# A change to a kernel

A Trainium2 kernel in Tile for eight cores. Each change is traced through the code before it is run; then its result is given, and at the end why.

## The inputs

From the reference program:

~~~python
D_MODEL = 2048
BATCH = 1
SEQ = 512
DEPTH = 2
NORM_EPS = 1e-6
BLOCK = 128
LRU_WIDTH = 1024
LRU_BLOCKS = 8
LRU_BLOCK_DIM = LRU_WIDTH // LRU_BLOCKS
CONV_WIDTH = 4
LRU_C = 8.0
SWA_Q_HEADS = 16
SWA_KV_HEADS = 2
SWA_HEAD_DIM = 64
SWA_GROUP = SWA_Q_HEADS // SWA_KV_HEADS
SWA_WIDTH = SWA_Q_HEADS * SWA_HEAD_DIM
SWA_KV_WIDTH = SWA_KV_HEADS * SWA_HEAD_DIM
WINDOW = 128
EVEN_SPLITS = [LRU_WIDTH, LRU_WIDTH, SWA_WIDTH, SWA_KV_WIDTH, SWA_KV_WIDTH, SWA_WIDTH]
EVEN_IN = sum(EVEN_SPLITS)
EVEN_MIX = LRU_WIDTH + SWA_WIDTH
MLA_HEADS = 8
MLA_Q_RANK = 768
MLA_KV_RANK = 512
MLA_NOPE = 128
MLA_ROPE = 64
MLA_V = 128
MLA_WIDTH = MLA_HEADS * MLA_V
ROPE_THETA = 10000.0
DIFF_HEADS = 8
DIFF_QK = 64
DIFF_V = 2 * DIFF_QK
DIFF_QK_WIDTH = DIFF_HEADS * 2 * DIFF_QK
DIFF_WIDTH = DIFF_HEADS * DIFF_V
DIFF_LAYER_IDX = 1
DIFF_LAMBDA_INIT = 0.8 - 0.6 * math.exp(-0.3 * DIFF_LAYER_IDX)
ODD_IN = sum(ODD_SPLITS)
ODD_MIX = MLA_WIDTH + DIFF_WIDTH
~~~

The reference program's inputs, by name, type and shape, before any split over the cores:

~~~text
x: bfloat16 [1, 512, 2048]
norm_gains: bfloat16 [2, 2048]
final_norm_gain: bfloat16 [2048]
l0_w_in: bfloat16 [2048, 4352]
l0_conv_w: bfloat16 [4, 1024]
l0_conv_b: bfloat16 [1024]
l0_gate_x_w: bfloat16 [8, 128, 128]
l0_gate_x_b: bfloat16 [8, 128]
l0_gate_a_w: bfloat16 [8, 128, 128]
l0_gate_a_b: bfloat16 [8, 128]
l0_lru_lambda: bfloat16 [1024]
l0_sinks: bfloat16 [16]
l0_w_out: bfloat16 [2048, 2048]
l1_w_in: bfloat16 [2048, 6464]
l1_q_norm: bfloat16 [768]
l1_w_uq: bfloat16 [768, 1536]
l1_kv_norm: bfloat16 [512]
l1_w_ukv: bfloat16 [512, 2048]
l1_lambda_q1: bfloat16 [64]
l1_lambda_k1: bfloat16 [64]
l1_lambda_q2: bfloat16 [64]
l1_lambda_k2: bfloat16 [64]
l1_subln: bfloat16 [128]
l1_w_out: bfloat16 [2048, 2048]
~~~

## The kernel

This version passes the check below. Parts that the changes do not touch are left out, as marked.

~~~python
import math
import ml_dtypes
import numpy as np
import concourse.bass as bass
from concourse import mybir
from concourse.replica_groups import get_cc_xor_peer_info
AL = mybir.AluOpType
AF = mybir.ActivationFunctionType
AX = mybir.AxisListType
BF = mybir.dt.bfloat16
F16 = mybir.dt.float16
F32 = mybir.dt.float32
I32 = mybir.dt.int32
ALLC = ("core_a", "core_b", "hbm")
LAMBDA_INIT = 0.8 - 0.6 * math.exp(-0.3)
NEG = -1e9
def input_shard_spec():
    return {
        "final_norm_gain": (ALLC,),
        "l0_conv_w": (None, ALLC),
        "l0_conv_b": (ALLC,),
        "l0_gate_x_w": (ALLC, None, None),
# ... lines 23 to 34 left out
def _consts():
# ... lines 36 to 48 left out
    for r in range(8):
        for p in range(8):
# ... lines 51 to 54 left out
            for half in (0, 64):
                sel[row, half + d] = 1.0
                if d < 32:
                    sel[row, 128 + half + d + 32] = 1.0
                else:
                    sel[row, 128 + half + d - 32] = -1.0
        sel[12 * r + 8, 256] = sel[12 * r + 9, 256] = 1.0
        sel[12 * r + 10, 257] = sel[12 * r + 11, 257] = 1.0
    return cb, csq, tk, sel.astype(np.float16)
def kernel(tc, ins, outs):
# ... lines 65 to 70 left out
    sel_d = nc.inline_tensor(sel_np, name="sel_d")
    pid = nc.sync.partition_id()
    pidg = pid // 4
    groups = [list(range(8))]
    with tc.sbuf_pool(name="sb", bufs=1) as sb, tc.psum_pool(name="ps", bufs=1) as ps:
        def TB(shape, dt, name):
            return sb.tile(shape, dt, name=name)
        p0c = tc.sbuf_pool(name="p0", bufs=1)
        p0 = p0c.__enter__()
        def T0(shape, dt, name):
            return p0.tile(shape, dt, name=name)
        def PA(name, dt=F32):
            return ps.tile([128, 512], dt, name=name, tag="A", bufs=4)
        def PS(name, dt=F32):
            return ps.tile([128, 512 if dt == F32 else 1024], dt, name=name, tag="S", bufs=2)
        def PT(name, dt=F32):
            return ps.tile([128, 512 if dt == F32 else 1024], dt, name=name, tag="T", bufs=2)
# ... lines 88 to 97 left out
        identb = cb[:, 0:128]
        xn = T0([128, 4, 2048], BF, "xn")
        wx = T0([128, 16, 128], BF, "wx")
        wq = T0([128, 16, 128], BF, "wq")
        wkv = T0([128, 16, 128], BF, "wkv")
        def ldx(j):
            nc.sync.dma_start(xn[:, :, 256 * j:256 * j + 256], x_d[:, :, 256 * j:256 * j + 256])
        for j in range(4):
            ldx(j)
        nc.sync.dma_start(wx[:, 0:8, :], w0[:, 0:8, bass.ds(pid * 128, 128)])
        for j in range(4, 8):
            ldx(j)
        nc.sync.dma_start(wx[:, 8:16, :], w0[:, 8:16, bass.ds(pid * 128, 128)])
        nc.sync.dma_start(wkv[:, :, 0:64], w0[:, :, bass.ds(pidg * 64 + 3072, 64)])
        nc.sync.dma_start(wkv[:, :, 64:128], w0[:, :, bass.ds(pidg * 64 + 3200, 64)])
        nc.sync.dma_start(wq[:], w0[:, :, bass.ds(pid * 128 + 2048, 128)])
        nc.gpsimd.dma_start(prm[16:20, :], ins["l0_conv_w"][:])
        nc.gpsimd.dma_start(prm[20:21, :], ins["l0_conv_b"][None, :])
        nc.gpsimd.dma_start(prm[21:22, :], ins["l0_gate_x_b"][:])
        nc.gpsimd.dma_start(prm[22:23, :], ins["l0_gate_a_b"][:])
        nc.gpsimd.dma_start(prm[24:25, :], ins["l1_subln"][None, :])
        wgx = TB([128, 128], BF, "wgx")
        wga = TB([128, 128], BF, "wga")
        nc.gpsimd.dma_start(wgx[:], ins["l0_gate_x_w"][0])
        nc.gpsimd.dma_start(wga[:], ins["l0_gate_a_w"][0])
        rows = TB([1, 1024], BF, "rows")
        nc.gpsimd.dma_start(rows[0:1, 160:162], ins["l0_sinks"][None, :])
        wlg = T0([128, 16, 128], BF, "wlg")
        nc.sync.dma_start(wlg[:], w0[:, :, bass.ds(pid * 128 + 1024, 128)])
        wsg = T0([128, 16, 128], BF, "wsg")
        nc.sync.dma_start(wsg[:], w0[:, :, bass.ds(pid * 128 + 3328, 128)])
        nc.sync.dma_start(rows[0:1, 0:96], ins["l1_q_norm"][None, :])
        nc.sync.dma_start(rows[0:1, 96:160], ins["l1_kv_norm"][None, :])
        nc.sync.dma_start(rows[0:1, 256:512], ins["final_norm_gain"][None, :])
        for i, n in enumerate(("l1_lambda_q1", "l1_lambda_k1", "l1_lambda_q2", "l1_lambda_k2")):
            nc.sync.dma_start(rows[0:1, 512 + 64 * i:576 + 64 * i], ins[n][None, :])
        xo = T0([128, 4, 256], BF, "xo")
        nc.sync.dma_start(xo[:], x_d[:, :, bass.ds(pid * 256, 256)])
        g1r = TB([2, 128], BF, "g1r")
        nc.sync.dma_start(g1r[:], ins["norm_gains"][1].rearrange("(r c) -> r c", c=128)[bass.ds(pid * 2, 2), :])
        wo0 = T0([128, 16, 256], BF, "wo0")
        nc.sync.dma_start(wo0[:], ins["l0_w_out"][:].rearrange("(k p) c -> p k c", p=128))
        wlat = TB([128, 16, 168], BF, "wlat")
        nc.sync.dma_start(wlat[:, :, 0:96], w1[:, :, bass.ds(pid * 96, 96)])
        nc.sync.dma_start(wlat[:, :, 96:160], w1[:, :, bass.ds(pid * 64 + 768, 64)])
        nc.sync.dma_start(wlat[:, :, 160:168], w1[:, :, bass.ds(pid * 8 + 1280, 8)])
        wl1 = {n: sb.tile([128, 16, 128], BF, name="w_" + n) for n in ("dq", "dk", "dv", "mg", "dg")}
        wl1_off = {"dq": 2368, "dk": 3392, "dv": 4416, "mg": 1344, "dg": 5440}
        wuq = TB([128, 6, 256], BF, "wuq")
        wukv = TB([128, 4, 256], BF, "wukv")
        wo1 = TB([128, 16, 256], BF, "wo1")
        sel = TB([96, 258], F16, "sel")
        def gated(dst, src, after):
            if after is not None:
                idx = tuple([slice(0, 1)] + [0] * (len(dst.shape) - 2) + [slice(0, 1)])
                nc.gpsimd.tensor_copy(dst[idx], after)
            nc.sync.dma_start(dst, src)
        def load_w1(n, after):
            gated(wl1[n][:], w1[:, :, bass.ds(pid * 128 + wl1_off[n], 128)], after)
        load_w1("dq", None)
        load_w1("dk", None)
        ya_all = TB([128, 8, 512], F16, "ya_all")
        yb_all = TB([128, 8, 512], F16, "yb_all")
        hxf = [TB([128, 4128], F16, "hx0"), TB([128, 4128], F16, "hx1")]
        hx = [h[:, 0:4096].rearrange("p (r f) -> p r f", r=8) for h in hxf]
        ssq_all = TB([8, 512], F32, "ssq_all")
        gq = TB([128, 6, 512], F16, "gq")
        gkv = TB([128, 4, 512], F16, "gkv")
        g3 = TB([96, 512], F16, "g3")
        yd_all = ya_all
        rcv = [hxf[t // 2][:, 2064 * (t % 2):2064 * (t % 2) + 2064].bitcast(F32).rearrange("p (r f) -> p r f", r=8) for t in range(4)]
        for h in hxf:
            nc.gpsimd.memset(h[:, 4096:4128], 0.0)
        identh = TB([128, 128], F16, "identh")
        onesf = TB([128, 128], F32, "onesf")
        onesb = TB([128, 128], BF, "onesb")
        mhalf = TB([128, 4], F32, "mhalf")
        p1_box = []
        def rsq(v, n, name, scale):
            vv = sb.tile([128, n], F32, name=name + "_v")
            nc.vector.tensor_scalar(vv[:], v, scale, 1e-6, op0=AL.mult, op1=AL.add)
            y = sb.tile([128, n], F32, name=name + "_y")
            nc.gpsimd.tensor_tensor(y[:], vv[:], mhalf[:, 0:n], op=AL.pow)
            return y
        def split_cols(col, name):
            hl = sb.tile([128, 2, 4], BF, name=name + "_hl")
            nc.gpsimd.tensor_copy(hl[:, 0, :], col)
            nc.gpsimd.tensor_tensor(hl[:, 1, :], col, hl[:, 0, :], op=AL.subtract)
            return hl
        def bcast_cols(hl, name):
            p = PT(name + "_p")
            for t in range(4):
                for e in range(2):
                    nc.tensor.matmul(p[:, 128 * t:128 * t + 128], lhsT=hl[:, e, t:t + 1].to_broadcast([128, 128]), rhs=identb, start=(e == 0), stop=(e == 1))
            r = (p1_box[0] if p1_box else sb).tile([128, 512], F32, name=name)
            nc.scalar.copy(r[:], p[:])
            return r
        with tc.manual_schedule(engines={mybir.EngineType.PE, mybir.EngineType.Pool}), tc.collective(
            replica_groups=groups,
            shared_outs=[t[:] for t in (ya_all, yb_all, hxf[0], hxf[1], ssq_all, gq, gkv, g3)],
            sems=20,
        ) as cc:
            sems = iter(cc.sems)
            def allgather(dst, src, pattern, **sizes):
                s = next(sems)
                inc = cc.remote_dma_broadcast_einops(dst, src, remote_sem=s, repeat=pattern, sizes=sizes or None)
                cc.wait_inc(s, inc, acquire=[dst])
            queue = []
            def push(cost, fn):
                queue.append((cost, fn))
            def fill(n):
                while queue and (n > 0 or queue[0][0] == 0):
                    c, fn = queue.pop(0)
                    fn()
                    n -= c
            def drain():
                fill(10 ** 6)
            def mm_t(dst, w, kt, rhs, st, sp):
                nc.tensor.matmul(dst[:], lhsT=w[:, kt, :], rhs=rhs, start=st, stop=sp)
            epsc = TB([128, 1], F32, "epsc")
            nc.vector.memset(epsc[:], 1e-6)
            nc.gpsimd.memset(mhalf[:], -0.5)
            nc.vector.memset(onesf[:], 1.0)
            nc.vector.memset(onesb[:], 1.0)
            nc.vector.tensor_copy(identh[:], identb)
            g0p = PT("g0p", BF)
            nc.tensor.transpose(g0p[:, 0:16], prm[0:16, :], identb[0:16, 0:16])
            g0c = TB([128, 16], F32, "g0c")
            nc.vector.tensor_copy(g0c[:], g0p[:, 0:16])
            hT = T0([128, 16, 512], BF, "hT")
            pzx = PA("pzx")
            ssq0 = TB([128, 4, 3], F32, "ssq0")
            sqj = T0([128, 1024], BF, "sqj")
            sqv = T0([128, 1024], BF, "sqv")
            sp4 = TB([128, 2], F32, "sp4")
            nc.scalar.activation(sp4[:, 0:1], lamc[:], AF.Softplus, scale=-1.0)
            nc.scalar.activation(sqj[:, 0:1], sp4[:, 0:1], AF.Sqrt)
            nc.vector.tensor_scalar(sp4[:, 1:2], sp4[:, 0:1], -4.0, None, op0=AL.mult)
            nc.vector.tensor_scalar(sp4[:, 0:1], sp4[:, 0:1], 4.0, None, op0=AL.mult)
            def xtr(j):
                tp = PS("tp", BF)
                for m in range(2):
                    for t in range(4):
                        c0 = 256 * j + 128 * m
                        nc.tensor.transpose(tp[:, 512 * m + 128 * t:512 * m + 128 * t + 128], xn[:, t, c0:c0 + 128], identb)
                for m in range(2):
                    kt = 2 * j + m
                    nc.vector.tensor_scalar(hT[:, kt, :], tp[:, 512 * m:512 * m + 512], g0c[:, kt:kt + 1], None, op0=AL.mult)
                if j in (3, 5, 7):
                    c0, c1 = {3: (0, 1024), 5: (1024, 1536), 7: (1536, 2048)}[j]
                    for t in range(4):
                        if j != 5 and t == 3:
                            nc.vector.tensor_tensor_reduce(out=sqv[:, 0:c1 - c0], in0=xn[:, t, c0:c1], in1=xn[:, t, c0:c1], scale=1.0, scalar=0.0,
                                                           op0=AL.mult, op1=AL.add, accum_out=ssq0[:, t, j // 2 - 1:j // 2])
                        else:
                            nc.scalar.activation(sqj[:, 0:c1 - c0], xn[:, t, c0:c1], AF.Square, accum_out=ssq0[:, t, j // 2 - 1:j // 2])
            def zx(kt):
                mm_t(pzx, wx, kt, hT[:, kt, :], kt == 0, kt == 15)
            for j in range(4):
                xtr(j)
            kz = T0([128, 2, 512], F16, "kz")
            nc.gpsimd.memset(kz[:], 0.0)
            vz = T0([128, 4, 2, 128], F16, "vz")
# ... lines 261 to 296 left out
            for t in range(4):
                for k4 in range(4):
                    def f(t=t, k4=k4):
                        for kt in range(4 * k4, 4 * k4 + 4):
                            nc.tensor.matmul(pzkv[:, 128 * t:128 * t + 128], lhsT=hT[:, kt, 128 * t:128 * t + 128], rhs=wkv[:, kt, :], start=(kt == 0), stop=(kt == 15))
                    push(1, f)
            kk = T0([128, 4, 128], F16, "kk")
            def kv_out():
                zkv = pzkv[:].rearrange("p (t c) -> p t c", t=4)
                r0b = r0[:].unsqueeze(2).to_broadcast([128, 4, 64])
                nc.vector.tensor_tensor(kk[:, :, 0:64], zkv[:, :, 0:64], r0b, op=AL.mult)
                nc.vector.tensor_tensor(vz[:, :, 0, 0:64], zkv[:, :, 64:128], r0b, op=AL.mult)
                nc.gpsimd.tensor_copy(kk[:, :, 64:128], kk[:, :, 0:64])
                nc.gpsimd.tensor_copy(vz[:, :, 1, 64:128], vz[:, :, 0, 0:64])
            push(0, kv_out)
            def k_tr():
                ktp = PT("ktp", F16)
                for t in range(4):
                    nc.tensor.transpose(ktp[:, 128 * t:128 * t + 128], kk[:, t, :], identh[:])
                nc.scalar.copy(kz[0:64, 0, :], ktp[0:64, 0:512])
                nc.vector.tensor_copy(kz[64:128, 1, :], ktp[64:128, 0:512])
            fill(7)
            rb0 = bcast_cols(split_cols(r0[:], "rb0"), "rb0")
            nc.vector.tensor_tensor(xin[:, 3:515], pzx[:], rb0[:], op=AL.mult)
            nc.scalar.activation(sqj[:, 0:1], rb0[:, 0:1], AF.Tanh)
            qT = T0([128, 512], F16, "qT")
            for kt in range(16):
                push(1, lambda kt=kt: mm_t(pzq, wq, kt, hT[:, kt, :], kt == 0, kt == 15))
                if kt == 5:
                    push(1, k_tr)
            push(0, lambda: nc.vector.scalar_tensor_tensor(qT[:], pzq[:], 0.125, rb0[:], op0=AL.mult, op1=AL.mult))
            fill(7)
            pcv = PT("pcv")
            for i in range(4):
                nc.tensor.matmul(pcv[:], lhsT=cdg[:, i, :], rhs=xin[:, i:i + 512], start=(i == 0), stop=(i == 3))
            xc = T0([128, 512], F16, "xc")
            nc.scalar.activation(xc[:], pcv[:], AF.Identity, bias=prc[:, 20:21])
            fill(5)
            pgi, pgr = PA("pgi"), PA("pgr")
            nc.tensor.matmul(pgr[:], lhsT=wga[:], rhs=xc[:], start=True, stop=True)
# ... lines 337 to 358 left out
            for kt in range(16):
                push(1, lambda kt=kt: mm_t(pzl, wlg, kt, hT[:, kt, :], kt == 0, kt == 15))
            def ya_out():
                nc.vector.tensor_tensor(gl[:], pzl[:], rb0[:], op=AL.mult)
                nc.scalar.activation(tl[:], gl[:], AF.Tanh, scale=0.5)
                nc.vector.scalar_tensor_tensor(gl[:], tl[:], 1.0, gl[:], op0=AL.add, op1=AL.mult)
                nc.vector.scalar_tensor_tensor(ya[:], hh[:], 0.5, gl[:], op0=AL.mult, op1=AL.mult)
                allgather(ya_all[:], ya[:], "R p f -> S p R f")
            push(0, ya_out)
            for kt in range(16):
                push(1, lambda kt=kt: mm_t(pzs, wsg, kt, hT[:, kt, :], kt == 0, kt == 15))
            gs, ts_ = lt, tr
            def gs_out():
                nc.vector.tensor_tensor(gs[:], pzs[:], rb0[:], op=AL.mult)
                nc.scalar.activation(ts_[:], gs[:], AF.Tanh, scale=0.5)
                nc.vector.scalar_tensor_tensor(gs[:], ts_[:], 1.0, gs[:], op0=AL.add, op1=AL.mult)
            push(0, gs_out)
            pw = T0([128, 4, 2, 256], F16, "pw")
            pwT = T0([128, 4, 4, 128], F16, "pwT")
            st4 = TB([128, 4, 12], F32, "st4")
            def swa_sc(n):
                sc = PS("sc")
                lo = 0 if n else 128
                for h in range(2):
                    nc.tensor.matmul(sc[:, 256 * h + lo:256 * h + 256], lhsT=identb, rhs=cb[:, 128 + lo:384], start=True, stop=False)
# ... lines 384 to 397 left out
            def swa_tr(n):
                tpp = PT("tpp", F16)
                lo = 0 if n else 128
                for h in range(2):
                    for b in range(lo // 128, 2):
                        nc.tensor.transpose(tpp[:, 256 * h + 128 * b:256 * h + 128 * b + 128], pw[:, n, h, 128 * b:128 * b + 128], identh[:])
                if n:
                    nc.scalar.copy(pwT[:, n, :, :].rearrange("p a b -> p (a b)"), tpp[:, 0:512])
                else:
                    for h in range(2):
                        nc.vector.tensor_copy(pwT[:, n, 2 * h + 1, :], tpp[:, 256 * h + 128:256 * h + 256])
            def swa_pv(n):
                todo = [(h, b) for h in range(2) for b in range(0 if n else 1, 2)]
                for i, (h, b) in enumerate(todo):
                    nc.tensor.matmul(po[:, 128 * n:128 * n + 128], lhsT=vz[:, n - 1 + b, h, :], rhs=pwT[:, n, 2 * h + b, :], start=(i == 0), stop=(i == len(todo) - 1))
            px = {}
            def px_res(m):
                px[m] = PA("px%d" % m)
                for t in range(4):
                    nc.tensor.matmul(px[m][:, 128 * t:128 * t + 128], lhsT=xo[:, t, 128 * m:128 * m + 128], rhs=identb, start=(t == 0), stop=False)
            def px_a(m, r):
                nc.tensor.matmul(px[m][:], lhsT=wo0[:, r, 128 * m:128 * m + 128], rhs=ya_all[:, r, :], start=False, stop=False)
            swa_sc(0)
            swa_sc(1)
            fill(12)
            po = PA("po")
            swa_tr(0)
            swa_sc(2)
            fill(6)
            swa_tr(1)
            swa_pv(0)
            swa_sc(3)
            fill(7)
            swa_tr(2)
            swa_pv(1)
            fill(5)
            swa_pv(2)
            swa_tr(3)
# ... lines 436 to 441 left out
            nc.vector.scalar_tensor_tensor(yb[:], gs[:], 0.5, po[:], op0=AL.mult, op1=AL.mult)
            allgather(yb_all[:], yb[:], "R p f -> S p R f")
            load_w1("dv", pwT[0:1, 2, 0, 0:1])
            px_res(1)
# ... lines 446 to 469 left out
            for m in range(2):
                for r in range(8):
                    nc.tensor.matmul(px[m][:], lhsT=wo0[:, 8 + r, 128 * m:128 * m + 128], rhs=yb_all[:, r, :], start=False, stop=(r == 7))
                nc.vector.scalar_tensor_tensor(h1[:, m, :], px[m][:], prc[:, 32 + m:33 + m], rb0[:], op0=AL.mult, op1=AL.mult)
                nc.scalar.activation(sq1[:, m, :], px[m][:], AF.Square)
                allgather(hx[m], h1[:, m, :], "R p f -> S p R f")
                nc.scalar.copy(x1b[:, m, :], px[m][:])
            for m in range(2):
                nc.tensor.matmul(pq1[0:1, :], lhsT=onesb[:, 0:1], rhs=sq1[:, m, :], start=(m == 0), stop=(m == 1))
            sqr = TB([1, 512], F32, "sqr")
            nc.vector.tensor_copy(sqr[:], pq1[0:1, :])
            allgather(ssq_all[:], sqr[:], "R p f -> S (R p) f")
            load_w1("dg", h1[0:1, 1, 0:1])
            dkz = TB([128, 2, 512], F16, "dkz")
            nc.gpsimd.memset(dkz[:], 0.0)
            p0c.__exit__(None, None, None)
            p1c = tc.sbuf_pool(name="p1", bufs=1, reuse_waits="tile")
            p1 = p1c.__enter__()
            p1_box.append(p1)
            def T1(shape, dt, name):
                return p1.tile(shape, dt, name=name)
# ... lines 491 to 495 left out
            def latd(t):
                return plat[t // 2][:, 168 * (t % 2):168 * (t % 2) + 168]
            def nat(m, r, dst, w, n, per):
                for t in range(4):
                    nc.tensor.matmul(dst(t), lhsT=hx[m][:, r, 128 * t:128 * t + 128], rhs=w[:, 2 * r + m, :n],
                                     start=(m == 0 and r == 0 and t % per == 0), stop=(m == 1 and r == 7 and t % per == per - 1))
            def tra(m, r, dst, w):
                mm_t(dst, w, 2 * r + m, hx[m][:, r, :], m == 0 and r == 0, m == 1 and r == 7)
            def lat_m(m):
                for r in range(8):
                    nat(m, r, latd, wlat, 168, 2)
            def dv_m(m, r):
                if m == 0 and r == 0:
                    pdv["p"] = PA("pdv")
                nat(m, r, lambda t: pdv["p"][:, 128 * t:128 * t + 128], wl1["dv"], 128, 4)
            sc_m = 192.0 ** -0.5
            lat_m(0)
            for r in range(8):
                tra(0, r, pdq, wl1["dq"])
            for r in range(8):
                tra(0, r, pdk, wl1["dk"])
            ps1 = PT("ps1")
            for t in range(4):
                nc.tensor.matmul(ps1[:, t:t + 1], lhsT=ssq_all[:, 128 * t:128 * t + 128], rhs=onesf[0:8, 0:1], start=True, stop=True)
            r1 = rsq(ps1[:, 0:4], 4, "nr1", 1.0 / 2048)
            r1s, r1h = T1([128, 4], F32, "r1s"), T1([128, 4], F32, "r1h")
            nc.gpsimd.tensor_tensor(r1s[:], r1[:], inv0[:], op=AL.mult)
            hl1 = split_cols(r1s[:], "rb1")
            nc.gpsimd.tensor_scalar(r1h[:], r1s[:], 0.5, None, op0=AL.mult)
            lat_m(1)
            for r in range(4):
                tra(1, r, pdq, wl1["dq"])
            rb1 = bcast_cols(hl1, "rb1")
            for r in range(4, 8):
                tra(1, r, pdq, wl1["dq"])
            gated(wuq[:, :, 0:192], ins["l1_w_uq"][:].rearrange("(p t) c -> p t c", t=6), r1s[0:1, 1:2])
            gated(wukv[:], ins["l1_w_ukv"][:].rearrange("(p t) c -> p t c", t=4), r1s[0:1, 2:3])
            gated(csq[:], csq_d[:], r1s[0:1, 0:1])
            gated(tk[:], tk_d[:], r1s[0:1, 1:2])
            gated(sel[:], sel_d[:], r1s[0:1, 2:3])
            nc.gpsimd.tensor_copy(wuq[:, :, 192:224], wuq[:, :, 160:192])
            nc.gpsimd.tensor_copy(wuq[:, :, 224:256], wuq[:, :, 128:160])
            lath = T1([128, 4, 172], F16, "lath")
            lss = T1([128, 4, 2], F32, "lss")
            lsj = T1([128, 96], BF, "lsj")
            for t in range(4):
                nc.vector.scalar_tensor_tensor(lath[:, t, 0:160], latd(t)[:, 0:160], r1s[:, t:t + 1], gbc[:, 0:160], op0=AL.mult, op1=AL.mult)
            for t in range(4):
                nc.scalar.activation(lsj[:, 0:96], latd(t)[:, 0:96], AF.Square, scale=r1s[:, t:t + 1], accum_out=lss[:, t, 0:1])
                nc.scalar.activation(lsj[:, 0:64], latd(t)[:, 96:160], AF.Square, scale=r1s[:, t:t + 1], accum_out=lss[:, t, 1:2])
            for i in range(2):
                nc.vector.tensor_tensor(lath[:, 2 * i:2 * i + 2, 160:168], plat[i][:, 0:336].rearrange("p (t c) -> p t c", t=2)[:, :, 160:168],
                                        r1s[:, 2 * i:2 * i + 2].unsqueeze(2).to_broadcast([128, 2, 8]), op=AL.mult)
            lh = lath[:, :, 168:172].rearrange("p t (a b) -> p t a b", b=2)
            nc.vector.tensor_copy(lh[:, :, :, 0], lss[:])
            nc.vector.tensor_tensor(lh[:, :, :, 1], lss[:], lh[:, :, :, 0], op=AL.subtract)
            sA, sB = T1([96, 512], F16, "sA"), T1([76, 512], F16, "sB")
            for r in range(4):
                tra(1, r, pdk, wl1["dk"])
            dqT = T1([128, 512], F16, "dqT")
            tpl = PT("tpl", F16)
            for t in range(4):
                nc.tensor.transpose(tpl[0:96, 128 * t:128 * t + 128], lath[:, t, 0:96], identh[:])
            nc.vector.tensor_copy(sA[:], tpl[0:96, 0:512])
            allgather(gq[:], sA[:], "R (i t) s -> S (R i) t s", t=6)
            for r in range(4, 8):
                tra(1, r, pdk, wl1["dk"])
            nc.vector.scalar_tensor_tensor(dqT[:], pdq[:], 0.125, rb1[:], op0=AL.mult, op1=AL.mult)
            for c in range(2):
                hs = slice(64 * c, 64 * c + 64)
                nc.vector.tensor_tensor(dkz[hs, c, :], pdk[hs, :], rb1[hs, :], op=AL.mult)
            dv = T1([128, 4, 128], F16, "dv")
            for m in range(2):
                for r in range(8):
                    push(1, lambda m=m, r=r: dv_m(m, r))
            push(0, lambda: nc.vector.tensor_tensor(dv[:], pdv["p"][:].rearrange("p (t c) -> p t c", t=4), r1s[:].unsqueeze(2).to_broadcast([128, 4, 128]), op=AL.mult))
            def lat_b():
                tplb = PT("tplb", F16)
                for t in range(4):
                    nc.tensor.transpose(tplb[0:76, 128 * t:128 * t + 128], lath[:, t, 96:172], identh[:])
                nc.scalar.copy(sB[:], tplb[0:76, 0:512])
                allgather(gkv[:], sB[0:64, :], "R (i t) s -> S (R i) t s", t=4)
                allgather(g3[:], sB[64:76, :], "R p s -> S (R p) s")
            pdg = PA("pdg")
            for m in range(2):
                for r in range(8):
                    push(1, lambda m=m, r=r: nat(m, r, lambda t: pdg[:, 128 * t:128 * t + 128], wl1["dg"], 128, 4))
            gd, td = T1([128, 4, 128], F32, "gd"), T1([128, 4, 128], F32, "td")
            def gd_out():
                for t in range(4):
                    nc.scalar.activation(td[:, t, :], pdg[:, 128 * t:128 * t + 128], AF.Tanh, scale=r1h[:, t:t + 1])
                nc.vector.scalar_tensor_tensor(gd[:], td[:], 1.0, pdg[:].rearrange("p (t c) -> p t c", t=4), op0=AL.add, op1=AL.mult)
            push(0, gd_out)
            pqn, pqr, pkn, pvm, pmg = {}, {}, {}, {}, {}
            qn, qr, kn, krT = (T1([128, 512], F16, n) for n in ("qn", "qr", "kn", "krT"))
            vm = T1([128, 4, 128], F16, "vm")
            rr = {}
            gm, tm = T1([128, 512], F32, "gm"), T1([128, 512], F32, "tm")
            def stats():
                psl = PT("psl")
                for t in range(4):
                    nc.tensor.matmul(psl[:, 2 * t:2 * t + 2], lhsT=g3[:, 128 * t:128 * t + 128], rhs=sel[:, 256:258], start=True, stop=True)
                lsv = T1([128, 2, 4], F32, "lsv")
                pslv = psl[:, 0:8].rearrange("p (t a) -> p t a", a=2)
                nc.vector.tensor_scalar(lsv[:, 0, :], pslv[:, :, 0], 1.0 / 768, 1e-6, op0=AL.mult, op1=AL.add)
                nc.vector.tensor_scalar(lsv[:, 1, :], pslv[:, :, 1], 1.0 / 512, 1e-6, op0=AL.mult, op1=AL.add)
                rr["rqk"] = T1([128, 8], F32, "rqk")
                nc.gpsimd.tensor_tensor(rr["rqk"][:, 4:8], lsv[:, 1, :], mhalf[:], op=AL.pow)
                rr["hlk"] = split_cols(rr["rqk"][:, 4:8], "rbk")
                nc.gpsimd.tensor_tensor(rr["rqk"][:, 0:4], lsv[:, 0, :], mhalf[:], op=AL.pow)
            def stats_b():
                rr["k"] = bcast_cols(rr["hlk"], "rbk")
            krc = T1([96, 2, 512], F16, "krc")
            def kr_pre():
                nc.gpsimd.tensor_tensor(krc[:, 0, :], g3[:], tk[:, 0:512], op=AL.mult)
                nc.gpsimd.tensor_tensor(krc[:, 1, :], g3[:], tk[:, 512:1024], op=AL.mult)
            def kr():
                pkr = PT("pkr")
                nc.tensor.matmul(pkr[:], lhsT=sel[:, 0:128], rhs=krc[:, 0, :], start=True, stop=False)
                nc.tensor.matmul(pkr[:], lhsT=sel[:, 128:256], rhs=krc[:, 1, :], start=False, stop=True)
                nc.scalar.copy(krT[:], pkr[:])
            def up(box, name, w, c0, g, t, nt):
                if t == 0:
                    box["p"] = PA(name)
                nc.tensor.matmul(box["p"][:], lhsT=w[:, t, c0:c0 + 128], rhs=g[:, t, :], start=(t == 0), stop=(t == nt - 1))
            for t in range(6):
                push(1, lambda t=t: up(pqn, "pqn", wuq, 0, gq, t, 6))
            push(0, lambda: nc.scalar.mul(qn[:], pqn["p"][:], sc_m))
            for t in range(4):
                push(1, lambda t=t: up(pkn, "pkn", wukv, 0, gkv, t, 4))
            push(1, stats_b)
            push(0, lambda: nc.vector.tensor_tensor(kn[:], pkn["p"][:], rr["k"][:], op=AL.mult))
            for t in range(6):
                push(1, lambda t=t: up(pqr, "pqr", wuq, 128, gq, t, 6))
            push(0, lambda: nc.vector.scalar_tensor_tensor(qr[:], pqr["p"][:], sc_m, csq[:], op0=AL.mult, op1=AL.mult))
            push(1, kr)
            for m in range(2):
                for r in range(8):
                    def f(m=m, r=r):
                        if m == 0 and r == 0:
                            pmg["p"] = PA("pmg")
                        tra(m, r, pmg["p"], wl1["mg"])
                    push(1, f)
            def gm_a():
                nc.vector.tensor_tensor(gm[:], pmg["p"][:], rb1[:], op=AL.mult)
                nc.scalar.activation(tm[:], gm[:], AF.Tanh, scale=0.5)
            def gm_b():
                nc.vector.scalar_tensor_tensor(gm[:], tm[:], 1.0, gm[:], op0=AL.add, op1=AL.mult)
            push(0, gm_a)
            for s_ in range(4):
                def f(s_=s_):
                    if s_ == 0:
                        pvm["p"] = PA("pvm")
                    for t in range(4):
                        nc.tensor.matmul(pvm["p"][:, 128 * s_:128 * s_ + 128], lhsT=gkv[:, t, 128 * s_:128 * s_ + 128], rhs=wukv[:, t, 128:256], start=(t == 0), stop=(t == 3))
                push(1, f)
            push(0, lambda: nc.vector.tensor_tensor(vm[:], pvm["p"][:].rearrange("p (t c) -> p t c", t=4), rr["rqk"][:, 4:8].unsqueeze(2).to_broadcast([128, 4, 128]), op=AL.mult))
            pod = {}
            pd_ = T1([128, 2, 4, 512], F16, "pd_")
# ... lines 655 to 658 left out
            def diff_sc(i):
                n = 128 * (i + 1)
                sc2 = []
                for c in range(2):
                    sc = PS("scd")
                    sc2.append(sc)
                    nc.tensor.matmul(sc[:, 0:n], lhsT=dqT[:, 128 * i:128 * i + 128], rhs=dkz[:, c, 0:n], start=True, stop=False)
                    nc.tensor.matmul(sc[:, n - 128:n], lhsT=identb, rhs=cb[:, 256:384], start=False, stop=True)
                    nc.vector.tensor_reduce(std[:, i, c:c + 1], sc[:, 0:n], axis=AX.X, op=AL.max, negate=True)
                    nc.scalar.activation(pd_[:, c, i, 0:n], sc[:, 0:n], AF.Exp, bias=std[:, i, c:c + 1], accum_out=std[:, i, 2 + c:3 + c])
            def diff_mx(i):
                n = 128 * (i + 1)
                nc.vector.reciprocal(std[:, i, 4:6], std[:, i, 2:4])
                nc.vector.scalar_tensor_tensor(std[:, i, 6:7], std[:, i, 5:6], nlam[:, 0:1], std[:, i, 2:3], op0=AL.mult, op1=AL.mult)
                nc.vector.scalar_tensor_tensor(pd_[:, 0, i, 0:n], pd_[:, 1, i, 0:n], std[:, i, 6:7], pd_[:, 0, i, 0:n], op0=AL.mult, op1=AL.add)
            def diff_tr(i):
                n = 128 * (i + 1)
                tpd = PT("tpd", F16)
                for b in range(i + 1):
                    nc.tensor.transpose(tpd[:, 128 * b:128 * b + 128], pd_[:, 0, i, 128 * b:128 * b + 128], identh[:])
                nc.scalar.copy(aT[:, i, 0:n], tpd[:, 0:n])
            def diff_pv(i):
                if not pod:
                    pod["p"] = PA("pod")
                for b in range(i + 1):
                    nc.tensor.matmul(pod["p"][:, 128 * i:128 * i + 128], lhsT=aT[:, i, 128 * b:128 * b + 128], rhs=dv[:, b, :], start=(b == 0), stop=(b == i))
                nc.vector.tensor_scalar(od[:, i, :], pod["p"][:, 128 * i:128 * i + 128], std[:, i, 4:5], None, op0=AL.mult)
                nc.scalar.activation(odq[:], od[:, i, :], AF.Square, scale=128.0 ** -0.5, accum_out=std[:, i, 7:8])
                nc.gpsimd.tensor_scalar(std[:, i, 7:8], std[:, i, 7:8], 1e-6, None, op0=AL.add)
                nc.gpsimd.tensor_tensor(rd[:, i:i + 1], std[:, i, 7:8], mhalf[:, 0:1], op=AL.pow)
                nc.gpsimd.tensor_tensor(rd[:, i:i + 1], rd[:, i:i + 1], r1s[:, i:i + 1], op=AL.mult)
# ... lines 690 to 693 left out
            def ydn_out(i):
                nc.vector.scalar_tensor_tensor(ydn[:, i, :], od[:, i, :], rd[:, i:i + 1], gd[:, i, :], op0=AL.mult, op1=AL.mult)
            def yd_out(i):
                tpy = PT("tpy", F16)
                nc.tensor.transpose(tpy[:, 0:128], ydn[:, i, :], identh[:])
                nc.scalar.activation(yd[i][:], tpy[:, 0:128], AF.Copy, scale=subl[:, 0:1])
                allgather(yd_t[:, i], yd[i][:], "R p f -> S p R f")
            pm = T1([128, 4, 512], F16, "pm")
            pmT = T1([128, 4, 512], F16, "pmT")
            stm = T1([128, 4, 4], F32, "stm")
            yc = [T1([128, 128], F16, "yc%d" % t) for t in range(4)]
            yc_t = yb_all[:].rearrange("p r f -> p (r f)").rearrange("p (t r f) -> p t r f", t=4, r=8)
            pf = {}
            def mla_sc(i):
                n = 128 * (i + 1)
                q0 = slice(128 * i, 128 * i + 128)
                sc = PS("scm")
                nc.tensor.matmul(sc[:, 0:n], lhsT=qn[:, q0], rhs=kn[:, 0:n], start=True, stop=False)
                nc.tensor.matmul(sc[:, 0:n], lhsT=qr[:, q0], rhs=krT[:, 0:n], start=False, stop=False)
                nc.tensor.matmul(sc[:, n - 128:n], lhsT=identb, rhs=cb[:, 256:384], start=False, stop=True)
                nc.vector.tensor_reduce(stm[:, i, 0:1], sc[:, 0:n], axis=AX.X, op=AL.max, negate=True)
                nc.vector.tensor_tensor(stm[:, i, 0:1], stm[:, i, 0:1], rr["rqk"][:, i:i + 1], op=AL.mult)
                nc.scalar.activation(pm[:, i, 0:n], sc[:, 0:n], AF.Exp, bias=stm[:, i, 0:1], scale=rr["rqk"][:, i:i + 1], accum_out=stm[:, i, 1:2])
            def mla_mx(i):
                n = 128 * (i + 1)
                nc.vector.reciprocal(stm[:, i, 1:2], stm[:, i, 1:2])
                nc.vector.tensor_scalar(pm[:, i, 0:n], pm[:, i, 0:n], stm[:, i, 1:2], None, op0=AL.mult)
            def mla_tr(i):
                n = 128 * (i + 1)
                tpm = PT("tpm", F16)
                for b in range(i + 1):
                    nc.tensor.transpose(tpm[:, 128 * b:128 * b + 128], pm[:, i, 128 * b:128 * b + 128], identh[:])
                nc.scalar.copy(pmT[:, i, 0:n], tpm[:, 0:n])
            def mla_pv(i):
                q0 = slice(128 * i, 128 * i + 128)
                poc = PT("poc")
                for b in range(i + 1):
                    nc.tensor.matmul(poc[:, 0:128], lhsT=vm[:, b, :], rhs=pmT[:, i, 128 * b:128 * b + 128], start=(b == 0), stop=(b == i))
                nc.vector.scalar_tensor_tensor(yc[i][:], poc[:, 0:128], 0.5, gm[:, q0], op0=AL.mult, op1=AL.mult)
                allgather(yc_t[:, i], yc[i][:], "R p f -> S p R f")
            def pf_d(t, r4):
                tt = slice(128 * t, 128 * t + 128)
                if r4 == 0:
                    pf[t] = PA("pf%d" % t)
                    for m in range(2):
                        nc.tensor.matmul(pf[t][:, 128 * m:128 * m + 128], lhsT=x1b[:, m, tt], rhs=identb, start=(m == 0), stop=False)
                for r in range(4 * r4, 4 * r4 + 4):
                    nc.tensor.matmul(pf[t][:, 0:256], lhsT=yd_t[:, t, r, :], rhs=wo1[:, 8 + r, :], start=False, stop=False)
            out_d = out[0].rearrange("(t p) d -> t p d", p=128)
            snd = [rcv[t][:, 0, :] for t in range(4)]
            def gather_to_rank0(t):
                s = next(sems)
                for arm in tc.SwitchCoreId([mybir.EngineType.Pool], n=128):
                    rank = arm.logical % 8
                    if rank:
                        peer = get_cc_xor_peer_info(arm.logical, rank)
                        cc.remote_dma(rcv[t][:, rank, :], snd[t], remote_sem=s, pid=peer.peer_pid,
                                      routing_id=peer.peer_routing_id, dma_engine_mask=peer.peer_dma_mask)
                    else:
                        total = 0
                        for r in range(1, 8):
                            total += get_cc_xor_peer_info(arm.logical + r, r).peer_dma_mask.bit_count()
                        cc.wait_inc(s, total, acquire=[rcv[t]])
            fsq = T1([128, 256], F32, "fsq")
            fst = T1([128, 4], F32, "fst")
            def fin(t):
                for r in range(8):
                    nc.tensor.matmul(pf[t][:, 0:256], lhsT=yc_t[:, t, r, :], rhs=wo1[:, r, :], start=False, stop=(r == 7))
                nc.vector.tensor_tensor(snd[t][:, 0:128].bitcast(BF), pf[t][:, 0:256], gbc[:, 256:512], op=AL.mult)
                nc.scalar.activation(fsq[:], pf[t][:, 0:256], AF.Square, accum_out=snd[t][:, 128:129])
                gather_to_rank0(t)
            rf = [T1([128, 1], F32, "rf%d" % t) for t in range(4)]
            def fin_b(t):
                nc.vector.tensor_reduce(fst[:, t:t + 1], rcv[t][:, :, 128], axis=AX.X, op=AL.add)
                nc.scalar.activation(rf[t][:], fst[:, t:t + 1], AF.Sqrt, bias=epsc[:, 0:1], scale=1.0 / 2048)
            def fin_c(t):
                nc.vector.reciprocal(rf[t][:], rf[t][:])
                ob = p1.tile([128, 8, 256], BF, name="ob%d" % t)
                nc.vector.tensor_scalar(ob[:], rcv[t][:, :, 0:128].bitcast(BF), rf[t][:, 0:1], None, op0=AL.mult)
                nc.sync.dma_start(out_d[t], ob[:].rearrange("p r c -> p (r c)"))
            with tc.manual_schedule(engines={mybir.EngineType.PE, mybir.EngineType.Pool, mybir.EngineType.DVE, mybir.EngineType.Activation}):
                fill(3)
                lat_b()
                fill(2)
                diff_sc(3)
                fill(6)
                diff_sc(2)
                diff_mx(3)
                load_w1("mg", pd_[0:1, 0, 3, 0:1])
                gated(wo1[:], ins["l1_w_out"][:].rearrange("(k p) c -> p k c", p=128), pd_[0:1, 0, 3, 0:1])
                fill(6)
                diff_tr(3)
                stats()
                kr_pre()
                diff_mx(2)
                fill(4)
                diff_pv(3)
                diff_sc(1)
                fill(4)
                diff_tr(2)
                diff_mx(1)
                fill(4)
                diff_pv(2)
                diff_sc(0)
                fill(4)
                diff_tr(1)
                diff_mx(0)
                fill(4)
                diff_pv(1)
                ydn_out(3)
                diff_tr(0)
                fill(3)
                yd_out(3)
                ydn_out(2)
                diff_pv(0)
                fill(4)
                yd_out(2)
                fill(7)
                ydn_out(1)
                mla_sc(3)
                mla_sc(2)
                ydn_out(0)
                fill(4)
                yd_out(1)
                mla_mx(3)
                fill(4)
                yd_out(0)
                mla_mx(2)
                fill(3)
                mla_tr(3)
                mla_sc(1)
                fill(4)
                mla_tr(2)
                mla_sc(0)
                mla_mx(1)
                drain()
                gm_b()
                mla_mx(0)
                nc.scalar.activation(fsq[:, 0:1], stm[:, 0, 1:2], AF.Sqrt)
                pf_d(3, 0)
                mla_tr(1)
                pf_d(3, 1)
                mla_pv(3)
                mla_tr(0)
                mla_pv(2)
                pf_d(2, 0)
                mla_pv(1)
                mla_pv(0)
                pf_d(2, 1)
                pf_d(1, 0)
                pf_d(1, 1)
                fin(3)
                fin(2)
                pf_d(0, 0)
                pf_d(0, 1)
                fin(1)
                fin_b(3)
                fin(0)
                fin_c(3)
                fin_b(2)
                fin_c(2)
                fin_b(1)
                fin_c(1)
                fin_b(0)
                fin_c(0)
            p1c.__exit__(None, None, None)
~~~

## The check

Each version is built for the chip and then run in the instruction-level simulator with its race detector on. The run must end, and the outputs must be finite and agree with the reference within bounds. A version can fail by a data race, a semaphore race, a deadlock, NaN or inf, wrong values, a read of memory that it has not written, or a refusal by the build. The simulator fills memory that was never written with NaN and refuses most reads of bytes that still belong to an earlier tile. Tile gives a tile its slot at its first write; tiles of one tag take their slots in the order in which the code first writes them, while other ready work may be reordered; a deadlock over slots is found when the kernel is built.

## Change 1, to the kernel above

~~~diff
--- before.py
+++ after.py
@@ -158,16 +158,17 @@
         load_w1("dk", None)
         ya_all = TB([128, 8, 512], F16, "ya_all")
         yb_all = TB([128, 8, 512], F16, "yb_all")
-        hxf = [TB([128, 4128], F16, "hx0"), TB([128, 4128], F16, "hx1")]
-        hx = [h[:, 0:4096].rearrange("p (r f) -> p r f", r=8) for h in hxf]
+        hxf = [TB([128, 4096], F16, "hx0"), TB([128, 4096], F16, "hx1")]
+        hx = [h[:].rearrange("p (r f) -> p r f", r=8) for h in hxf]
         ssq_all = TB([8, 512], F32, "ssq_all")
-        gq = TB([128, 6, 512], F16, "gq")
-        gkv = TB([128, 4, 512], F16, "gkv")
+        gqf = TB([128, 3072], F16, "gqf")
+        gq = gqf[:].rearrange("p (t s) -> p t s", t=6)
+        gkvf = TB([128, 2064], F16, "gkvf")
+        gkv = gkvf[:, 0:2048].rearrange("p (t s) -> p t s", t=4)
         g3 = TB([96, 512], F16, "g3")
         yd_all = ya_all
-        rcv = [hxf[t // 2][:, 2064 * (t % 2):2064 * (t % 2) + 2064].bitcast(F32).rearrange("p (r f) -> p r f", r=8) for t in range(4)]
-        for h in hxf:
-            nc.gpsimd.memset(h[:, 4096:4128], 0.0)
+        rcv = [b[:, 0:2064].bitcast(F32).rearrange("p (r f) -> p r f", r=8) for b in (gkvf, gqf, hxf[0], hxf[1])]
+        nc.gpsimd.memset(gkvf[:, 2048:2064], 0.0)
         identh = TB([128, 128], F16, "identh")
         onesf = TB([128, 128], F32, "onesf")
         onesb = TB([128, 128], BF, "onesb")
@@ -194,7 +195,7 @@
             return r
         with tc.manual_schedule(engines={mybir.EngineType.PE, mybir.EngineType.Pool}), tc.collective(
             replica_groups=groups,
-            shared_outs=[t[:] for t in (ya_all, yb_all, hxf[0], hxf[1], ssq_all, gq, gkv, g3)],
+            shared_outs=[t[:] for t in (ya_all, yb_all, hxf[0], hxf[1], ssq_all, gqf, gkvf, g3)],
             sems=20,
         ) as cc:
             sems = iter(cc.sems)
@@ -557,7 +558,7 @@
             for t in range(4):
                 nc.tensor.transpose(tpl[0:96, 128 * t:128 * t + 128], lath[:, t, 0:96], identh[:])
             nc.vector.tensor_copy(sA[:], tpl[0:96, 0:512])
-            allgather(gq[:], sA[:], "R (i t) s -> S (R i) t s", t=6)
+            allgather(gq, sA[:], "R (i t) s -> S (R i) t s", t=6)
             for r in range(4, 8):
                 tra(1, r, pdk, wl1["dk"])
             nc.vector.scalar_tensor_tensor(dqT[:], pdq[:], 0.125, rb1[:], op0=AL.mult, op1=AL.mult)
@@ -574,7 +575,7 @@
                 for t in range(4):
                     nc.tensor.transpose(tplb[0:76, 128 * t:128 * t + 128], lath[:, t, 96:172], identh[:])
                 nc.scalar.copy(sB[:], tplb[0:76, 0:512])
-                allgather(gkv[:], sB[0:64, :], "R (i t) s -> S (R i) t s", t=4)
+                allgather(gkv, sB[0:64, :], "R (i t) s -> S (R i) t s", t=4)
                 allgather(g3[:], sB[64:76, :], "R p s -> S (R p) s")
             pdg = PA("pdg")
             for m in range(2):
@@ -584,8 +585,8 @@
             def gd_out():
                 for t in range(4):
                     nc.scalar.activation(td[:, t, :], pdg[:, 128 * t:128 * t + 128], AF.Tanh, scale=r1h[:, t:t + 1])
+            def gd_b():
                 nc.vector.scalar_tensor_tensor(gd[:], td[:], 1.0, pdg[:].rearrange("p (t c) -> p t c", t=4), op0=AL.add, op1=AL.mult)
-            push(0, gd_out)
             pqn, pqr, pkn, pvm, pmg = {}, {}, {}, {}, {}
             qn, qr, kn, krT = (T1([128, 512], F16, n) for n in ("qn", "qr", "kn", "krT"))
             vm = T1([128, 4, 128], F16, "vm")
@@ -768,9 +769,11 @@
                 nc.scalar.activation(rf[t][:], fst[:, t:t + 1], AF.Sqrt, bias=epsc[:, 0:1], scale=1.0 / 2048)
             def fin_c(t):
                 nc.vector.reciprocal(rf[t][:], rf[t][:])
-                ob = p1.tile([128, 8, 256], BF, name="ob%d" % t)
-                nc.vector.tensor_scalar(ob[:], rcv[t][:, :, 0:128].bitcast(BF), rf[t][:, 0:1], None, op0=AL.mult)
-                nc.sync.dma_start(out_d[t], ob[:].rearrange("p r c -> p (r c)"))
+                for e, eng in enumerate((nc.sync, nc.scalar) if t == 0 else (nc.sync,)):
+                    n = 4 if t == 0 else 8
+                    ob = p1.tile([128, n, 256], BF, name="ob%d%d" % (t, e))
+                    nc.vector.tensor_scalar(ob[:], rcv[t][:, n * e:n * e + n, 0:128].bitcast(BF), rf[t][:, 0:1], None, op0=AL.mult)
+                    eng.dma_start(out_d[t][:, 256 * n * e:256 * n * (e + 1)], ob[:].rearrange("p r c -> p (r c)"))
             with tc.manual_schedule(engines={mybir.EngineType.PE, mybir.EngineType.Pool, mybir.EngineType.DVE, mybir.EngineType.Activation}):
                 fill(3)
                 lat_b()
@@ -798,15 +801,17 @@
                 fill(4)
                 diff_tr(1)
                 diff_mx(0)
+                gd_out()
+                gd_b()
                 fill(4)
                 diff_pv(1)
+                diff_tr(0)
                 ydn_out(3)
-                diff_tr(0)
-                fill(3)
+                fill(4)
                 yd_out(3)
                 ydn_out(2)
                 diff_pv(0)
-                fill(4)
+                fill(3)
                 yd_out(2)
                 fill(7)
                 ydn_out(1)
@@ -828,6 +833,8 @@
                 mla_mx(1)
                 drain()
                 gm_b()
+                for t in (3, 2, 1, 0):
+                    nc.vector.memset(rcv[t][:, :, 128:129], 1.0)
                 mla_mx(0)
                 nc.scalar.activation(fsq[:, 0:1], stm[:, 0, 1:2], AF.Sqrt)
                 pf_d(3, 0)
@@ -846,10 +853,10 @@
                 fin(2)
                 pf_d(0, 0)
                 pf_d(0, 1)
+                fin_b(3)
                 fin(1)
-                fin_b(3)
+                fin_c(3)
                 fin(0)
-                fin_c(3)
                 fin_b(2)
                 fin_c(2)
                 fin_b(1)
~~~

### Trace

1. Hunks in order.
 - Buffers: `hx0`/`hx1` shrink from 4128 to 4096 fp16 columns. `gq` and `gkv` become views of the tiles `gqf` (3072) and `gkvf` (2064). `rcv[0..3]` move to `gkvf`, `gqf`, `hxf[0]`, `hxf[1]`. The pad memset moves to `gkvf[:, 2048:2064]`.
 - `shared_outs` names `gqf` and `gkvf`.
 - Two allgathers take the views directly.
 - `gd_out` loses its last instruction to `gd_b` and leaves the queue.
 - `fin_c(0)` is split into two tiles and two DMAs, from sync and scalar.
 - Both `gd` functions are called after `diff_mx(0)`; `diff_tr(0)` moves before `ydn_out(3)`; fills 3,4 become 4,3.
 - DVE memsets of `rcv[t][:, :, 128:129]` appear after `gm_b()`.
 - `fin_b(3)` moves before `fin(1)`, and `fin_c(3)` before `fin(0)`.

2. Sizes. `rcv[t]` spans 2064 fp16 = 4128 bytes = 1032 fp32 = 8 × 129. It fits `gkvf` (2064), `gqf` (3072) and both `hxf` (4096). `gqf` is 6 × 512 = 3072 and the `gkv` view is 4 × 512 = 2048, so both rearranges are exact. An allgather into such a view has the form already used for `hx[m]`, a rearranged slice. `gq[:, t, :]` and `gkv[:, t, 128*s_:...]` index the same bytes as before. Space does not grow: each hx loses 64 bytes per partition, and `gkvf` gains 32.

3. Are all bytes of `rcv` written before a peer core reads them in `fin_b`/`fin_c`? `gqf[:, 0:2064]` and the two hx tiles are filled by allgathers. `gkvf[:, 0:2048]` is filled by its allgather and 2048:2064 by the Pool memset. No unwritten byte remains; the old hx pad memset goes together with the pad itself.

4. Do the four buffers still hold data that is needed when the new memset lands? It writes fp32 column 128 of each 129, through the middle of `gkv`, `gq` and `hx`.
 - Readers of `gkv` are the `pkn` and `pvm` matmuls; of `gq`, `pqn` and `pqr`; of `hx`, the lat, dq, dk, dv, dg and mg matmuls.
 - All queued ones are issued by `drain()`, and the memsets follow it. Tile orders a write after the PE reads of the same bytes, and these PE instructions do not depend on later DVE work.
 - Incoming gq, gkv and hx data were acquired by `cc.wait_inc(s, inc, acquire=[dst])` before those reads. No late gather write can follow the memset.

5. Can a peer's final send reach rank 0 before rank 0's memset, so that 1.0 replaces a real sum or a race appears? A peer sends `snd[3]` after `fin(3)`, whose matmuls read `yc_t[:, 3, r, :]` for r = 0..7. That includes rank 0's `yc[3]`, written by DVE in `mla_pv(3)`. DVE is manually scheduled, and on rank 0 all four memsets come before that write. The Trainium skill describes VectorE's queue as strict FIFO; Tile's wait for the `yc[3]` tick on the in-order engine therefore also covers earlier DVE ticks. The chain is memset, `yc[3]`, rank 0's broadcast, the peer's wait, the peer's `pf`, the peer's send. For t = 2, 1, 0 the sends come later still. The same chain covers rank 0's PE reads, because they stand earlier on PE than the matmuls that the `yc[3]` write waits for.

6. Does the memset disturb the sums? On rank 0, rows 1..7 are replaced whole: each remote row is 129 fp32, column 128 included. Row 0 is `snd[t]`, whose column 128 is overwritten by `accum_out=snd[t][:, 128:129]`. Before the change that cell held stale hx data and the result was right, so the output overwrites rather than adds. On peers the reduction is seven ones plus a nonnegative sum, so Sqrt gets a positive input. Their stale fp16 bits read as bf16 are finite when the fp16 values were finite, since a finite pattern of at most 0x7BFF has no all-ones bf16 exponent.

7. Is `gd` ready, and does holding `pdg` longer exhaust tag A (4 slots)? Run the fills.
 - fill(3) and fill(2) give dv 1–5; fill(6) reaches dv 11; the next fill(6) does dv 12–16, the zero-cost dv copy and pdg 1.
 - The next four fills of 4 give pdg 5, pdg 9, pdg 13, then pdg 16 and pqn 1.
 - `gd_out()` and `gd_b()` then come after the last pdg matmul. Before the first `gd` reader, `ydn_out(3)`, `gd` is written.
 - First writes in tag A are pdv, pdg, pod, pqn. That is four tiles, with pdv already read by the dv copy. `pqn` is thus not forced to wait for pdg.

8. Later trips. The fill(4) after `gd_b` gives pqn 2–5. After `ydn_out(3)`, fill(4) gives pqn 6, the qn copy and pkn 1–3. After `diff_pv(0)`, fill(3) gives pkn 4, `stats_b`, the kn product and pqr 1. fill(7) gives pqr 2–6, the qr product, kr and pmg 1. By pkn the pdv slot is free; by pqr `gd_b` has been issued and pqn copied; by pmg pod has had its last read in `diff_pv(0)`. No first write waits for a reader that stands behind it on PE. `mla_sc(3)` still comes after kr and kn.

9. Tag T around the moved `diff_tr(0)`: `tpd` is copied by ACT at once, then `tpy`, `rbk_p` and `pkr` follow, each with its reader directly behind it. `diff_mx(0)` precedes the transpose and `diff_pv(0)` follows the copy. This closes.

10. Can `fin_b(3)` before `fin(1)` hang rank 0? DVE there waits for gather 3. Each peer's send 3 needs only yc and yd blocks, all broadcast before `fin`; nothing from rank 0's `fin(1)`. Pool takes gathers in the order 3, 2, 1, 0 on every core. `fin_b(3)` reads hx1, whereas `fin(1)` writes `gqf`, so there is no overlap. The four pf tiles fit tag A's four slots. Semaphores: eight early allgathers, four yd, four yc and four gathers make 20, as `sems=20`.

11. `fin_c`: for t = 0, n = 4 and e = 0, 1 give rank rows 0:4 and 4:8, to columns 0:1024 and 1024:2048. Each `ob` is [128, 4, 256] = 1024 columns. For other t, n = 8 and e = 0 cover everything. Total bytes match the old four tiles. DMA from ACT is HWDGE, a plain copy with no cast, and the destinations are disjoint.

12. Weighing. No fault was found. The riskiest new access is the DVE memset into shared receive buffers. It is closed on the read side by `drain()` standing before it, and against remote sends by `fin` needing rank 0's `yc[3]`, which follows it on DVE. The remaining doubt is the left-out code and the builder's view of local writes to shared outputs. The forecast is a pass.

Verdict before the run: it passes the check (chance of passing: 85 in 100).

### Result

The version passed the check.

## Why change 1 passed

A near version failed with a data race:

~~~text
concourse.bass_interp.WorkerRaceCondition: Worker process crashed during simulation: 1 (exit code 1)
Worker 1 raised bass_rust.RaceCondition: Multi-core race on hx1_175: prior op issued by core 0, current op issued by core 2 (detected on core 0)
WRITE(hx1_175) without proper synchronization with prior op WRITE(hx1_175) which is core 0 Pool instruction #63, but this WRITE is only synchronized with core 0 Pool instructions through #62.
Prior Instruction I-1359 :  PL Memset wait:S[PE_88]>=643 out=[dt.float32@hx1_175_set+128:[[2048, 128], [129, 8]]] mode=Const constant=1065353216  update:S[Pool_88]++1 layer=timed_kernel
[cut]
~~~

From that version to this one:

~~~diff
--- before.py
+++ after.py
@@ -835,5 +835,5 @@
                 gm_b()
                 for t in (3, 2, 1, 0):
-                    nc.gpsimd.memset(rcv[t][:, :, 128:129], 1.0)
+                    nc.vector.memset(rcv[t][:, :, 128:129], 1.0)
                 mla_mx(0)
                 nc.scalar.activation(fsq[:, 0:1], stm[:, 0, 1:2], AF.Sqrt)
~~~

The place most likely to break is the new `nc.vector.memset(rcv[t][:, :, 128:129], 1.0)`. It writes core 0's receive buffers, into which peers later push with `cc.remote_dma(rcv[t][:, rank, :], snd[t], ...)`. No explicit handshake tells a peer that the memset is done, so the order must come through data.

It does. All four memsets precede, on DVE, the write of `yc[3]` in `mla_pv(3)`. Core 0 broadcasts `yc[3]` after that DVE instruction. Each peer's `fin(3)` reads `yc_t[:, 3, r, :]` for every r before it fills and sends `snd[3]`. Those reads wait for the broadcast's count because `allgather` names the buffer in `acquire=[dst]`; the `cc.wait_inc` call itself holds no engine. The other sends come later.

The near version puts the memset on Pool. Its message names core 0's Pool instruction #63, a Memset on `hx1`, which is `rcv[3]` and so the loop's first. Core 2's write is ordered only after Pool instructions through #62. The `yc[3]` chain carries DVE's progress and not that memset's completion; standing earlier on Pool than the broadcast did not count. The Trainium skill's GPSIMD page says completion gates what waits on the instruction's semaphore and does not hold back the next Pool instruction. The deciding rule, that a peer's write needs a chain through the memset's completion, comes from the message.

On a chip. No chip run of this version is shown, and a pass in the simulator leaves that open.

The trace in hindsight. The forecast was right. Step 5 decided it: memset, `yc[3]`, broadcast, the peer's `fin`, the peer's send. Recounted: 8 × 129 = 1032 fp32 = 2064 fp16; the fills reach pdg 16 and pqn 1 before `gd_out()`; 8 + 4 + 4 + 4 = 20 semaphores. Step 5's FIFO argument is tightened by the count: likely each DVE instruction raises one counter, so waiting for the `yc[3]` count includes the memsets. Steps 7 and 8 rest on left-out lines for the earlier tiles `plat`, `pdq` and `pdk`, whose tags are not printed. The pass settles, in the simulator, step 12's doubt about local writes to shared outputs.

To carry over. When a local write is added to a buffer that peers later write remotely, trace from that write's own engine to data each peer must receive before it sends; a write on Pool merely issued before the broadcast is not covered by a chain that carries only DVE's progress.
